# Hybrid encoder layer: mLSTM, gated mixing, convolutional FFN with Strassen-type products

A Trainium2 kernel in Tile, and a series of changes to it. Each change is traced through the code, then its result is given.

The kernel computes one encoder layer: projections, an mLSTM branch beside a gated spatial branch, an output projection with layer norm, then a convolutional feed-forward block and a second layer norm. The fp32 operands of the projections and of the feed-forward block are split into a high and a low F32R part, and `mm3` or an equivalent loop forms three TensorE matmuls per product; the larger products use seven-product block schemes. Weights pass through a ring of five `WH`/`WL` slots, where `done`, `done_elem` and `done_step` prepare the operand ten elements ahead. PSUM holds two tags of four banks, `mm` and `sm`, and `tmp` rotates small SBUF tiles. Data dependencies on buffers and slots order ScalarE, VectorE, GpSimd, TensorE and the DMAs; the last product runs under `tc.manual_schedule()`.

## The inputs

The reference program's inputs, by name, type and shape:

~~~text
x: float32 [1, 1024, 1024]
w_in: float32 [1, 1024, 2568]
b_igate: float32 [1, 4]
b_fgate: float32 [1, 4]
qk_conv_w: float32 [1, 4, 512]
qk_conv_b: float32 [1, 512]
sgu_w: float32 [1, 4, 128, 128]
sgu_b: float32 [1, 4, 128]
sgu_ln_g: float32 [1, 4, 128]
sgu_ln_b: float32 [1, 4, 128]
mh_norm_g: float32 [1, 4, 128]
w_out: float32 [1, 1024, 1024]
ln1_g: float32 [1, 1024]
ln1_b: float32 [1, 1024]
ffn_w_up: float32 [1, 1024, 5632]
ffn_conv_w: float32 [1, 3, 2816]
ffn_conv_b: float32 [1, 2816]
ffn_w_down: float32 [1, 2816, 1024]
ln2_g: float32 [1, 1024]
ln2_b: float32 [1, 1024]
~~~

## The kernel

This version passes the check below. Parts that the changes do not touch are left out, as marked.

~~~python
from contextlib import ExitStack
import concourse.bass as bass
import concourse.tile as tile
from concourse import mybir
from concourse._compat import with_exitstack
from concourse.masks import make_identity
F32 = mybir.dt.float32
F32R = mybir.dt.float32r
AF = mybir.ActivationFunctionType
ALU = mybir.AluOpType
PSUM = bass.MemoryType.PSUM
DRAM = bass.MemoryType.DRAM
P = 128
D = 1024
T = 1024
NT = T // P
NK = D // P
NF = 22
NC = NF // 2
H = 4
DK = 64
DV = 128
EPS = 1e-5
ALPHA = 2.0 ** 0.25
KSCALE = DK ** -0.5
NSW = 5
NWARM = 6
NRAW = 4
SLOT = 1040
@with_exitstack
def hybrid_encoder_layer(ctx, tc, xT, x, w_qk, w_vg, w_au, w_av, w_o, w_out, w_up, w_down,
# ... lines 32 to 34 left out
    pool = ctx.enter_context(tc.tile_pool(name="static", bufs=1))
    tmp = ctx.enter_context(tc.tile_pool(name="tmp", bufs=2))
    psum = ctx.enter_context(tc.tile_pool(name="psum", bufs=4, space=PSUM))
    dpool = ctx.enter_context(tc.tile_pool(name="dram", bufs=1, space=DRAM))
    XH = [pool.tile([P, NK, 512], F32R, name=f"XH{i}") for i in range(2)]
    XL = [pool.tile([P, NK, 512], F32R, name=f"XL{i}") for i in range(2)]
    WH = [pool.tile([P, SLOT], F32R, name=f"WH{i}") for i in range(NSW)]
    WL = [pool.tile([P, SLOT], F32R, name=f"WL{i}") for i in range(NSW)]
    RW = pool.tile([P, NRAW * SLOT // 2], F32, name="RW")
    RAW = [RW[:, i * (SLOT // 2):(i + 1) * (SLOT // 2)] for i in range(NRAW)]
    AP_ = [pool.tile([P, 2064], F32, name=f"AP{i}") for i in range(2)]
    ACC = [AP_[i // 2][:, (i % 2) * 1032:(i % 2) * 1032 + 1032] for i in range(4)]
    ACC += [pool.tile([P, 1032 if i < 6 else 1024], F32, name=f"ACC{i}") for i in range(4, 8)]
    QK, U = ACC[0:4], ACC[4:8]
    JJ = pool.tile([P, 2048], F32R, name="JJ")
    J = [JJ[:, i * 1024:(i + 1) * 1024] for i in range(2)]
    V = [pool.tile([P, 1032], F32, name=f"V{i}") for i in range(4)]
    late = {3: V[0], 9: V[2], 10: V[3]}
    fcw = pool.tile([P, 3 * NF], F32, name="fcw")
    fcb = pool.tile([P, NF], F32, name="fcb")
    gates = pool.tile([P, 2, NT, H], F32, name="gates")
    ectx, eright = ExitStack(), ExitStack()
    early = ectx.enter_context(tc.tile_pool(name="early", bufs=1))
    earlyr = eright.enter_context(tc.tile_pool(name="earlyr", bufs=1, side="right"))
    TXE = [early.tile([P, NK, 512], F32R, name=f"TXE{i}") for i in range(2)]
    T3E = earlyr.tile([P, 4, 512], F32R, name="T3E")
    mctx, rctx, fpool_r = ExitStack(), ExitStack(), ExitStack()
    def mmps(name="mm"):
        return psum.tile([P, 512], F32, name="mm")
    def smps():
        return psum.tile([P, 512], F32, name="sm")
    def split_hi(hi, src):
        nc.scalar.copy(hi, src)
    def split_lo(lo, src, hi):
        nc.vector.tensor_tensor(lo, src, hi.bitcast(F32), op=ALU.subtract)
    chunks = []
    def add(ap, n):
        chunks.append((ap, n))
        return len(chunks) - 1
# ... lines 74 to 76 left out
    c_vg = [add(lambda n: load_vg(n - c_vg[0]), 1040) for _ in range(7)]
    c_av = [add(w_av[j], 1024) for j in range(4)]
    c_o = [add(w_o[j], 1024) for j in range(4)]
    c_out = [add(w_out[k * P:(k + 1) * P, :], 1024) for k in range(4)]
    NMIX = len(chunks)
    E0 = 2 * NMIX
    E1 = E0 + 7 * NF
    nraw = 0
    def load_part(n, lo, hi, first=False):
        nonlocal nraw
        raw = RAW[nraw % NRAW][:, 0:hi - lo]
        nraw += 1
        h, l = WH[n % NSW][:, lo:hi], WL[n % NSW][:, lo:hi]
        if first:
            load_x(0, 0, U)
            for a, b in ((0, P), (P, hi - lo)):
                nc.sync.dma_start(raw[:, a:b], chunks[n][0][:, lo + a:lo + b])
                split_hi(h[:, a:b], raw[:, a:b])
                split_lo(l[:, a:b], raw[:, a:b], h[:, a:b])
            return
        nc.sync.dma_start(raw, chunks[n][0][:, lo:hi])
        if n < 4:
            split_hi(h, raw)
            split_lo(l, raw, h)
            return
        with tc.high_priority():
            split_hi(h, raw)
            split_lo(l, raw, h)
    def load(n):
        if n < NMIX and callable(chunks[n][0]):
            chunks[n][0](n)
        elif n < NMIX:
            cols = chunks[n][1]
            load_part(n, 0, cols // 2)
            load_part(n, cols // 2, cols)
        else:
            prep(2 * n)
    ASEQ = [(p, j) for p in range(2) for j in ("S2", "S3", "A22", "S1", "S4")]
    asrc = {}
    def load_as(i):
        for q in range(2):
            p, name = ASEQ[2 * i + q]
            if name == "S2":
                a11, a12, a21, a22 = (RW[:, j * 512:(j + 1) * 512] for j in range(4))
                for j in range(2):
                    nc.sync.dma_start(RW[:, j * 1024:(j + 1) * 1024], w_au[2 * p + j])
                s3 = tmp.tile([P, 512], F32, name="t2", bufs=4)
                nc.vector.tensor_tensor(s3, a11, a21, op=ALU.subtract)
                nc.vector.tensor_tensor(a21, a21, a22, op=ALU.add)
                nc.vector.tensor_tensor(a11, a21, a11, op=ALU.subtract)
                nc.vector.tensor_tensor(a12, a12, a11, op=ALU.subtract)
                asrc.update(S2=a11, S3=s3, A22=a22, S1=a21, S4=a12)
            split(2 * (c_as[0] + i) + q, asrc[name])
    VPRODS = ("P2", "P1", "P5", "P6", "P3", "P7", "P4")
    nvr = 0
    def load_vg(j):
        name = VPRODS[j]
        def raw_vg(f, k, i, dst=None):
            nonlocal nvr
            if dst is None:
                dst = RAW[nvr % 2]
                nvr += 1
            nc.sync.dma_start(dst, w_vg[f, k, :, i * 520:(i + 1) * 520])
            return dst
        for i in range(2):
# ... lines 142 to 152 left out
            elif name == "P3":
                src = raw_vg(0, 1, i)
                nc.vector.tensor_tensor(src, src, ch, op=ALU.subtract)
            elif name == "P7":
                src, other = raw_vg(0, 0, i), raw_vg(1, 0, i)
                nc.vector.tensor_tensor(src, src, other, op=ALU.subtract)
            else:
                src = raw_vg(1, 1, i)
            n = c_vg[j] % NSW
# ... lines 162 to 164 left out
    def elem(e, n=1):
        s_, o = (e // 2) % NSW, (e % 2) * 512
        return WH[s_][:, o:o + n * 512], WL[s_][:, o:o + n * 512]
    EARLY = 3
    SEQ = [(p, j) for p in range(EARLY) for j in (0, 1)] + [(p, j) for p in range(EARLY) for j in range(2, 7)]
    SEQ += [(p, j) for p in range(EARLY, NF) for j in range(7)]
    POS = {pj: E0 + i for i, pj in enumerate(SEQ)}
    GU = RW[:, 0:2048]
    def raw_of(p, j, n=1):
        if j in (0, 1):
            return (late[3] if p == 1 else RW)[:, j * 512:(j + n) * 512]
        if j == 6:
            return RW[:, 1536:2048]
        return AP_[0][:, (j - 2) * 512:(j - 2 + n) * 512]
    def load_up(p, parts=(0, 1)):
        for i in parts:
            nc.sync.dma_start(GU[:, i * 1024:(i + 1) * 1024], w_up[p, i])
    def sums(p):
        a11, a12, s2, s1, s3, s4, a22 = (raw_of(p, j) for j in range(7))
        a21 = RW[:, 1024:1536]
        nc.vector.tensor_tensor(s1, a21, a22, op=ALU.add)
        nc.vector.tensor_tensor(s2, s1, a11, op=ALU.subtract)
        nc.vector.tensor_tensor(s3, a11, a21, op=ALU.subtract)
        nc.vector.tensor_tensor(s4, a12, s2, op=ALU.subtract)
    def runs(s, left=False):
        if s >= 7 * NC:
            return []
        if s == 7 * NC - 1:
            return [(s, 1)] if left else []
        return [(s, 2)] if s // NC == (s + 1) // NC else [(s, 1), (s + 1, 1)]
    PRODS = ("P2", "P1", "P5", "P6", "P3", "P7", "P4")
    TSRC = {"P1": (0, 0), "P5": (0, 1), "P6": (1, 1), "P3": (1, 1), "P7": (0, 0), "P2": (1, 0), "P4": (1, 0)}
    wdn = w_down.rearrange("(c q p) d -> q p c d", q=2, p=P)
    TR = [late[9][:, 0:1024], late[10][:, 0:1024], RW[:, 0:1024], RW[:, 1024:2048]]
    ntr = 0
    def load_t(dst, name, c, n):
        q, hf = TSRC[name]
        nc.sync.dma_start(dst, wdn[q][:, c:c + n, hf * 512:hf * 512 + 512])
    def prep_t(s, n):
        nonlocal ntr
        name, c = PRODS[s // NC], s % NC
        ch = chain[0][:, c * 512:(c + n) * 512] if chain else None
        if name == "P1":
            raw = ch
        else:
            raw = TR[ntr % 4][:, 0:n * 512]
            ntr += 1
        load_t(raw.rearrange("p (c d) -> p c d", c=n), name, c, n)
        if name in ("P5", "P6", "P7", "P4"):
            if name in ("P5", "P6"):
                nc.vector.tensor_tensor(ch, raw, ch, op=ALU.subtract)
                raw = ch
            elif name == "P7":
                nc.vector.tensor_tensor(raw, ch, raw, op=ALU.subtract)
            else:
                nc.vector.tensor_tensor(raw, raw, ch, op=ALU.subtract)
        wh, wl = t_op(s, n)
        split_hi(wh, raw)
        split_lo(wl, raw, wh)
    def t_op(s, n=1):
        return (JJ[:, 0:512], JJ[:, 512:1024]) if s == 7 * NC - 1 else elem(E1 + s, n)
    chain = []
    def split(e, src, n=1):
        wh, wl = elem(e, n)
        split_hi(wh, src)
        split_lo(wl, src, wh)
    def prep(e):
        if e >= E1:
            for s, n in runs(e - E1):
                prep_t(s, n)
            return
        i = e - E0
        two = SEQ[i:i + 2]
        if i == 0:
            load_up(0)
        if two[0][0] == two[1][0] and two[0][1] in (0, 2, 3, 4):
            p, j = two[0]
            if j == 2 and p > 0:
                sums(p)
            split(e, raw_of(p, j, 2), 2)
            return
        for q, (p, j) in enumerate(two):
            if j == 2 and p > 0:
                sums(p)
            split(e + q, raw_of(p, j))
            if j == 6 and p + 1 < NF:
                load_up(p + 1)
    def done_elem(e):
        if e % 2 == 1:
            prep(e - 1 + 2 * NSW)
    def done(n):
        if n + NSW < NMIX + 3:
            load(n + NSW)
    def wv(n, a):
        return (WH[n % NSW][:, 0:chunks[n][1]].rearrange("p (a b) -> p a b", a=a),
                WL[n % NSW][:, 0:chunks[n][1]].rearrange("p (a b) -> p a b", a=a))
    nc.vector.memset(ACC[3][:, 0:P], 0.0)
    warm = smps()
    for _ in range(NWARM):
        nc.tensor.matmul(warm[:, 0:P], ACC[3][:, 0:P], ACC[3][:, 0:P], start=True, stop=True)
    def load_x(k, hf, stage):
        raw = stage[k // 2][:, (k % 2) * 512:(k % 2) * 512 + 512]
        nc.sync.dma_start(raw, xT[k * P:(k + 1) * P, hf * 512:(hf + 1) * 512])
        if k == 0 and hf == 0:
            nc.vector.tensor_copy(XH[hf][:, k, :], raw)
        else:
            split_hi(XH[hf][:, k, :], raw)
        split_lo(XL[hf][:, k, :], raw, XH[hf][:, k, :])
# ... lines 273 to 281 left out
    ident = pool.tile([P, P], F32, name="ident")
    make_identity(nc, ident)
    negh = pool.tile([P, H], F32, name="negh")
    nc.gpsimd.memset(negh, -0.5)
    qkcw = pool.tile([P, 16], F32, name="qkcw")
    nc.sync.dma_start(qkcw, qk_cw)
    qkcb = pool.tile([P, 4], F32, name="qkcb")
    nc.sync.dma_start(qkcb, qk_cb)
    gbias = pool.tile([P, 2, H], F32, name="gbias")
    nc.sync.dma_start(gbias[:, 0, :], b_i.partition_broadcast(P))
    nc.sync.dma_start(gbias[:, 1, :], b_f.partition_broadcast(P))
    sgb = pool.tile([P, 2, H], F32, name="sgb")
    nc.sync.dma_start(sgb[:, 0, :], sgu_g)
    nc.sync.dma_start(sgb[:, 1, :], sgu_be)
    def rstd_of(var, n):
        ve = tmp.tile([P, n], F32, name=f"ve{n}")
        nc.vector.tensor_scalar(ve, var, EPS, None, op0=ALU.add)
        rs = tmp.tile([P, n], F32, name=f"rs{n}")
        nc.gpsimd.tensor_tensor(rs, ve, negh[:, 0:n], op=ALU.pow)
        return rs
    for f in range(4):
        nc.gpsimd.memset(QK[f][:, 0:3], 0.0)
    def mm3(ps, lh, ll, rh, rl, first, last, more=False):
        nc.tensor.matmul(ps, lh, rh, start=first, stop=False, skip_group_check=more)
        nc.tensor.matmul(ps, lh, rl, start=False, stop=False, skip_group_check=more)
        nc.tensor.matmul(ps, ll, rh, start=False, stop=last, skip_group_check=more)
    XOPE = {"B11": (XH[0][:, 0:4, :], XL[0][:, 0:4, :]), "B21": (XH[0][:, 4:8, :], XL[0][:, 4:8, :]),
# ... lines 309 to 311 left out
    def split_to(xop, k, src):
        s3 = src[:, 0:1024].rearrange("p (k t) -> p k t", k=2)
        split_hi(xop[0][:, k:k + 2, :], s3)
        split_lo(xop[1][:, k:k + 2, :], s3, xop[0][:, k:k + 2, :])
    def x_sums(i):
        b11, b21, b12, b22 = U[i][:, 0:1024], U[2 + i][:, 0:1024], V[i][:, 0:1024], V[2 + i][:, 0:1024]
        nc.vector.tensor_tensor(b22, b22, b12, op=ALU.subtract)
        split_to(XOPE["T3"], 2 * i, b22)
        nc.vector.tensor_tensor(b12, b12, b11, op=ALU.subtract)
        nc.vector.tensor_tensor(b11, b22, b11, op=ALU.add)
        split_to(XOPE["T2"], 2 * i, b11)
        nc.vector.tensor_tensor(b21, b21, b11, op=ALU.subtract)
        split_to(XOPE["T4"], 2 * i, b21)
# ... lines 325 to 332 left out
    for f in range(4):
        fs = slice(f * P, (f + 1) * P)
        ps = mmps()
        for k in range(NK):
            wh, wl = wv(c_qk[k // 2], 2)
            mm3(ps, wh[:, k % 2, fs], wl[:, k % 2, fs], XH[1][:, k, :], XL[1][:, k, :], k == 0, k == NK - 1)
            if f == 3 and k % 2 == 1:
                done(c_qk[k // 2])
        nc.scalar.copy(QK[f][:, 515:1027], ps)
        for o in (0, 512):
            ct = tmp.tile([P, 512], F32, name="t2", bufs=4)
            nc.scalar.activation(ct, QK[f][:, o + 3:o + 515], AF.Identity, bias=qkcb[:, f:f + 1], scale=qkcw[:, f * 4 + 3:f * 4 + 4])
            for j in (2, 1, 0):
                nc.vector.scalar_tensor_tensor(ct, QK[f][:, o + j:o + j + 512], qkcw[:, f * 4 + j:f * 4 + j + 1], ct,
                                               op0=ALU.mult, op1=ALU.add)
            nc.scalar.activation(QK[f][:, o:o + 512], ct, AF.Silu)
        if f == 0:
            for i in range(2):
                x_sums(i)
    for i in range(2):
        split_to(XOPE["T1"], 2 * i, V[i])
    uv = [s_[:, 0:1024].rearrange("p (c h i) -> p c h i", c=2, h=H) for s_ in U]
    def u_out(f, hf, src):
        for i in range(2):
            nc.scalar.activation(uv[2 * hf + i][:, :, f, :], src[:, i * 256:(i + 1) * 256].rearrange("p (c t) -> p c t", c=2), AF.Gelu)
    def a_product(ps, e, name, first):
        wh, wl = (w.rearrange("p (k f) -> p k f", k=4) for w in elem(e))
        xh, xl = XOPE[name]
        for k in range(4):
            mm3(ps, wh[:, k, :], wl[:, k, :], xh[:, k, :], xl[:, k, :], first and k == 0, k == 3, not first)
        if e % 2 == 1:
            done(e // 2)
    def half():
        return tmp.tile([P, 512], F32, name="t2", bufs=4)
    ab = []
    for p in range(2):
        A, B, c11 = mmps(), smps(), half()
        ab.append(A)
        a_product(A, 2 * c_au[p], "B11", True)
# ... lines 372 to 375 left out
    for p in range(2):
        A, B, c12, z = ab[p], smps(), half(), half()
        e = 2 * c_as[0] + 5 * p
        a_product(A, e, "T2", False)
        nc.scalar.copy(c12, A)
        a_product(A, e + 1, "T3", False)
        nc.scalar.copy(z, A)
        a_product(A, e + 2, "T4", False)
        u_out(2 * p + 1, 0, A)
# ... lines 385 to 391 left out
    for i in (0, 1, 2, 3):
        nc.gpsimd.memset(vaug[i][:, :, :, DV:DV + 1], 1.0)
    def xs(t):
        ts_ = slice((t % 4) * P, (t % 4 + 1) * P)
        return XH[t // 4][:, :, ts_], XL[t // 4][:, :, ts_]
    def token_major(cset, t, width, ngrp, pss, last=NT - 1):
        xh, xl = xs(t)
        for k in range(NK):
            wh, wl = wv(cset[k // 2], 2)
            for lhs, rhs, i in ((xh, wh, 0), (xh, wl, 1), (xl, wh, 2)):
                for g in range(ngrp):
                    nc.tensor.matmul(pss[g][:, 0:width], lhs[:, k, :], rhs[:, k % 2, g * width:(g + 1) * width],
                                     start=(k == 0 and i == 0), stop=(k == NK - 1 and i == 2))
            if t == last and k % 2 == 1:
                done(cset[k // 2])
    def v_product(name, bank, first):
        n = c_vg[VPRODS.index(name)]
        wh, wl = (w[n % NSW][:, 0:1040].rearrange("p (k f) -> p k f", k=4) for w in (WH, WL))
        xh, xl = XOPE[VOP[name]]
        for t in range(4):
            ts_ = slice(t * P, (t + 1) * P)
            for k in range(4):
                mm3(bank[t][:, 0:260], xh[:, k, ts_], xl[:, k, ts_], wh[:, k, :], wl[:, k, :], first and k == 0, k == 3, not first)
        done(n)
    VOP = {"P1": "B11", "P2": "B21", "P3": "B22", "P4": "T4", "P5": "T1", "P6": "T2", "P7": "T3"}
    def v_take(bank, th, g, fresh):
        for i in range(4):
            t = 4 * th + i
            v = vaug[t // 2][:, t % 2, 2 * g:2 * g + 2, 0:DV]
            new = bank[i][:, 0:256].rearrange("p (h d) -> p h d", h=2)
            if fresh:
                nc.scalar.copy(v, new)
            else:
                nc.vector.tensor_tensor(v, v, new, op=ALU.add)
            nc.vector.tensor_tensor(gates[:, g, t, :], bank[i][:, 256:260], gbias[:, g, :] if fresh else gates[:, g, t, :], op=ALU.add)
    A, B = [mmps() for _ in range(4)], [smps() for _ in range(4)]
# ... lines 428 to 431 left out
    B = [smps() for _ in range(4)]
# ... lines 433 to 449 left out
    mix = mctx.enter_context(tc.tile_pool(name="mix", bufs=1, reuse_waits="tile"))
    mtmp = rctx.enter_context(tc.tile_pool(name="mtmp", bufs=2, side="right", reuse_waits="tile"))
    Y = [mix.tile([P, 1024], F32, name=f"Y{i}") for i in range(2)]
    M = [mix.tile([P, 1024], F32, name=f"M{i}") for i in range(2)]
    SC = mix.tile([P, 1024], F32, name="SC")
    mhg = mix.tile([P, 512], F32, name="mhg")
# ... lines 456 to 461 left out
    ones = mix.tile([P, P], F32, name="ones")
    nc.gpsimd.memset(ones, 1.0)
    R = NT * H
    g0 = M[1]
    def gt(i):
        return g0[0:R, i * P:(i + 1) * P]
    ge = mix.tile([R, 4], F32, name="ge")
    rows = mix.tile([P, 2 * R], F32, name="rows")
    mrow = mix.tile([P, R + H], F32, name="mrow")
    dec = mix.tile([P, R], F32, name="dec")
    decp = mix.tile([P, NT, 2], F32, name="decp")
    dg = mix.tile([R, 2, R], F32, name="dg")
    mcol = mix.tile([R, 2], F32, name="mcol")
    scr = dpool.tile([2, NT, H, P], F32, name="scr")
    x1d = dpool.tile([NT, P, D], F32, name="x1d")
    sd = dpool.tile([7, NC, P, 512], F32, name="sd")
    ctok = mix.tile([P, 3, NT, H], F32, name="ctok")
# ... lines 479 to 481 left out
    wib = [mix.tile([P, 4, 2, P], F32, name=f"wib{i}") for i in range(2)]
# ... lines 483 to 530 left out
    def gates_2():
        tp2 = smps()
        for i, s_ in enumerate((uu, bm, kv)):
            nc.tensor.transpose(tp2[:, i * R:(i + 1) * R], s_, ident[0:R, 0:R])
        nc.vector.tensor_copy(ctok.rearrange("p a c h -> p (a c h)"), tp2[:, 0:3 * R])
        for i in range(2):
            for q in range(2):
                for f in range(2):
                    nc.sync.dma_start(wib[i][q * 64:(q + 1) * 64, :, f, :], scr[1, 4 * i:4 * i + 4, 2 * f + q, :].partition_broadcast(64))
    Cst = None
    yv = [s_[:, 0:1024].rearrange("p (c h d) -> p c h d", c=2, h=H) for s_ in (Y[0], Y[1], V[0], V[1])]
    def load_m(p):
        mt = M[p % 2][:, 0:1024]
        nc.sync.dma_start(mt, scr[0, 2 * p:2 * p + 2].rearrange("c h t -> (c h t)").partition_broadcast(P))
        m3 = mt.rearrange("p (a t) -> p a t", t=P)
        nc.gpsimd.affine_select(out=m3, in_=m3, pattern=[[0, 2 * H], [1, P]], compare_op=ALU.is_ge, fill=1.0e30,
                                base=0, channel_multiplier=-1)
    def exp_m(p):
        m3 = M[p % 2][:, 0:1024].rearrange("p (a t) -> p a t", t=P)
        for a in range(2 * H):
            nc.scalar.activation(m3[:, a, :], m3[:, a, :], AF.Exp, bias=ctok[:, 0, 2 * p + a // H, a % H:a % H + 1], scale=-1.0)
    stS, Cs = {}, {}
    def va_of(c):
        return vaug[c // 2][:, c % 2]
    def scores(c):
# ... lines 556 to 563 left out
        for q in range(2):
            ps = pss[q]
            s_ = mtmp.tile([P, 2, P], F32, name=f"st{q}")
# ... lines 567 to 570 left out
        if c < NT - 1:
# ... lines 572 to 574 left out
            kw = mtmp.tile([P, H, DK], F32, name="kw")
# ... lines 576 to 578 left out
        if c > 0:
            qw = mtmp.tile([P, 2, P], F32, name="qw")
# ... lines 581 to 585 left out
    def outputs(c):
        st, kw, qw = stS.pop(c)
        va = va_of(c)
        if c < NT - 1:
# ... lines 590 to 594 left out
            Cn = Cs[c + 1] = mtmp.tile([P, 2, DV + 1], F32, name="Cst")
# ... lines 596 to 601 left out
        den = tmp.tile([P, 2, 2], F32, name="den")
        bst = tmp.tile([P, H, 6], F32, name="bst")
        mv = tmp.tile([P, H, 2], F32, name="mv")
# ... lines 605 to 623 left out
        rr = tmp.tile([P, H], F32, name="rr")
        nc.vector.tensor_tensor(rr, den4, ctok[:, 1, c, :], op=ALU.max)
        nc.vector.reciprocal(rr, rr)
        ff = tmp.tile([P, H], F32, name="ff")
# ... lines 628 to 632 left out
    def finish(c):
        mv, rr, rs = fin.pop(c)
        ff = tmp.tile([P, H], F32, name="ff")
        nc.vector.tensor_tensor(ff, rs, rr, op=ALU.mult)
        nb = tmp.tile([P, H], F32, name="nb")
        nc.vector.scalar_tensor_tensor(nb, mv[:, :, 0], -1.0, ff, op0=ALU.mult, op1=ALU.mult)
        for h in range(H):
            y = yv[c // 2][:, c % 2, h, :]
            nc.scalar.activation(y, y, AF.Identity, bias=nb[:, h:h + 1], scale=ff[:, h:h + 1])
    unit = 0
    FIRST = 5
    def mlstm_step():
        nonlocal unit
        if unit == 0:
            gates_0()
        elif unit == 1:
            gates_1()
        elif unit == 2:
            gates_2()
            load_m(0)
            load_m(1)
        elif unit == 3:
            exp_m(0)
            exp_m(1)
        c = unit - FIRST
        if 2 <= c <= NT + 1:
            finish(c - 2)
        if 1 <= c <= NT:
            outputs(c - 1)
        if 0 <= c < NT:
            scores(c)
        if c in (2, 4):
            exp_m(c // 2 + 1)
        unit += 1
    def gated(c):
        vg = vgs.pop(c)
        pg = smps()
        for h in range(H):
            nc.tensor.matmul(pg[:, h * P:(h + 1) * P], vg[:, h, :], swT[:, h, :], start=True, stop=True)
        sv = vg.rearrange("p h d -> p (h d)")
        for h in range(H):
            hs = slice(h * P, (h + 1) * P)
            nc.vector.scalar_tensor_tensor(sv[:, hs], pg[:, hs], sgb[:, 0, h:h + 1], sbb[:, hs], op0=ALU.mult, op1=ALU.add)
        uc = uv[c // 2][:, c % 2].rearrange("p h i -> p (h i)")
        nc.vector.tensor_tensor(uc, uc, sv, op=ALU.mult)
    vgs, vst = {}, {}
    def vnorm(c):
        vg, (mv, rs) = vgs[c], vst.pop(c)
        for h in range(H):
            nc.vector.tensor_scalar(vg[:, h, :], vg[:, h, :], mv[:, h, 0:1], rs[:, h:h + 1], op0=ALU.subtract, op1=ALU.mult)
    def gate_bias():
        pr = smps()
        nc.tensor.matmul(pr, ones, swT.rearrange("p h i -> p (h i)"), start=True, stop=True)
        for h in range(H):
            hs = slice(h * P, (h + 1) * P)
            nc.vector.scalar_tensor_tensor(sbb[:, hs], pr[:, hs], sgb[:, 1, h:h + 1], sbb[:, hs], op0=ALU.mult, op1=ALU.add)
    for c in range(NT):
        ps = mmps()
        token_major(c_av, c, 512, 1, [ps])
        if c == 0:
            gate_bias()
        if c >= 2:
            gated(c - 2)
        if c >= 1:
            vnorm(c - 1)
        mlstm_step()
        vg = vgs[c] = tmp.tile([P, H, P], F32, name="t2", bufs=4)
        nc.scalar.activation(vg.rearrange("p h d -> p (h d)"), ps, AF.Gelu)
        bst = tmp.tile([P, H, 6], F32, name="bst2")
        mv = tmp.tile([P, H, 2], F32, name="mv2")
        for h in range(H):
            nc.vector.bn_stats(bst[:, h, :], vg[:, h, :])
            nc.vector.bn_aggr(mv[:, h, :], bst[:, h, :])
        vst[c] = (mv, rstd_of(mv[:, :, 1], H))
    WX = [[w[0].rearrange("p k t -> p (k t)")[:, j * 1024:(j + 1) * 1024] for j in range(4)] for w in (XH, XL)]
    def load_wx(j):
        nonlocal nraw
        for hf in range(2):
            cs = slice(hf * 512, hf * 512 + 512)
            raw = RAW[nraw % NRAW][:, 0:512]
            nraw += 1
            nc.sync.dma_start(raw, w_out[(4 + j) * P:(5 + j) * P, cs])
            split_hi(WX[0][j][:, cs], raw)
            split_lo(WX[1][j][:, cs], raw, WX[0][j][:, cs])
    for t in range(NT):
# ... lines 718 to 726 left out
        og = tmp.tile([P, 512], F32, name="t2", bufs=4)
# ... lines 728 to 732 left out
    jp = fpool_r.enter_context(tc.tile_pool(name="jp", bufs=1, side="right", reuse_waits="tile"))
    T3L = jp.tile([P, 4, 512], F32R, name="T3L")
    J += [T3L.rearrange("p k t -> p (k t)")[:, i * 1024:(i + 1) * 1024] for i in range(2)]
    acc = [a[:, 0:1024] for a in ACC]
    def yj(i):
        return J[i % 4][:, 0:512], J[i % 4][:, 512:1024]
    def prep_y(t):
        ya, yb = yj(2 * t), yj(2 * t + 1)
        src = uv[t // 2][:, t % 2].rearrange("p h i -> p (h i)")
        split_hi(ya[0], src)
        split_lo(ya[1], src, ya[0])
        pt = smps()
        for h in range(H):
            nc.tensor.transpose(pt[:, h * P:(h + 1) * P], yv[t // 2][:, t % 2, h, :], ident)
        split_hi(yb[0], pt)
        split_lo(yb[1], pt, yb[0])
        return ya, yb
    def proj(t, ys, pss, ks_):
        for k in ks_:
            yh, yl = ys[k // 4]
            if k < 4:
                wh, wl = WH[c_out[k] % NSW], WL[c_out[k] % NSW]
            else:
                wh, wl = WX[0][k - 4], WX[1][k - 4]
            ks = slice((k % 4) * P, (k % 4 + 1) * P)
            for l_, r_, i in ((yh, wh, 0), (yh, wl, 1), (yl, wh, 2)):
                for g in range(2):
                    nc.tensor.matmul(pss[g], l_[:, ks], r_[:, g * 512:(g + 1) * 512], start=(k == 0 and i == 0),
                                     stop=(k == 7 and i == 2))
            if t == NT - 1 and k < 4:
                done(c_out[k])
    lng = [late[9][:, 0:1024], late[10][:, 0:1024]]
    nc.sync.dma_start(lng[0], ln1_g.partition_broadcast(P))
    nc.sync.dma_start(lng[1], ln1_b.partition_broadcast(P))
    def stats(a, pieces):
        bst = tmp.tile([P, len(pieces), 6], F32, name=f"lst{len(pieces)}")
        for i, (lo, hi) in enumerate(pieces):
            nc.vector.bn_stats(bst[:, i, :], a[:, lo:hi])
        return bst
    def moments(bst):
        mv = tmp.tile([P, 2], F32, name="lmv")
        nc.vector.bn_aggr(mv, bst.rearrange("p a b -> p (a b)"))
        return mv
    HALVES = ((0, 512), (512, 1024))
    def shift_of(mv, rs):
        nb = tmp.tile([P, 1], F32, name="lnb")
        nc.vector.tensor_scalar(nb, mv[:, 0:1], rs, -1.0, op0=ALU.mult, op1=ALU.mult)
        return nb
    def ln_dve(a, lng, mv):
        nc.vector.scalar_tensor_tensor(a, a, mv[:, 0:1], lng[0], op0=ALU.subtract, op1=ALU.mult)
        rs = rstd_of(mv[:, 1:2], 1)
        nc.vector.scalar_tensor_tensor(a, a, rs, lng[1], op0=ALU.mult, op1=ALU.add)
    def normalise(t, rs, nb):
        nc.scalar.activation(acc[t], acc[t], AF.Identity, bias=nb, scale=rs)
    XOP = {"B11": (XH[1][:, 0:4, :], XL[1][:, 0:4, :]), "B21": (XH[1][:, 4:8, :], XL[1][:, 4:8, :]),
           "T1": (XH[0][:, 0:4, :], XL[0][:, 0:4, :]), "B22": (XH[0][:, 4:8, :], XL[0][:, 4:8, :])}
    late_puts = {"TX": [], "X1": [], "T3": []}
    def x1T(t):
        ts_ = slice((t % 4) * P, (t % 4 + 1) * P)
        raw = acc[t] if t < NT - 1 else lng[0]
        a3 = raw.rearrange("p (k t) -> p k t", k=NK)
        for g in range(2):
            pt = smps()
            for i in range(4):
                k = g * 4 + i
                nc.tensor.transpose(pt[:, i * P:(i + 1) * P], acc[t][:, k * P:(k + 1) * P], ident)
            nc.scalar.copy(raw[:, g * 512:(g + 1) * 512], pt)
        def put(xh, xl, src):
            split_hi(xh[:, :, ts_], src)
            split_lo(xl[:, :, ts_], src, xh[:, :, ts_])
# ... lines 803 to 806 left out
        t3 = tmp.tile([P, 512], F32, name="t2", bufs=4).rearrange("p (k t) -> p k t", k=4)
# ... lines 808 to 814 left out
    def puts(kind):
        for f in late_puts[kind]:
            f()
        late_puts[kind].clear()
    ys = prep_y(0)
    for t in range(NT):
        nc.sync.dma_start(acc[t], x[t * P:(t + 1) * P, :])
        pss = [mmps(), mmps()]
        if t == NT - 1:
            nc.sync.dma_start(late[3][:, 0:1024], w_up[1, 0])
            sums(0)
            load_up(2, (0,))
        proj(t, ys, pss, range(4))
        nys = prep_y(t + 1) if t < NT - 1 else None
        if t == NT - 2:
            mctx.close()
            fctx = ExitStack()
            ffn = fctx.enter_context(tc.tile_pool(name="ffn", bufs=1, reuse_waits="tile"))
            TX24 = [ffn.tile([P, NK, 512], F32R, name=f"TX{i}") for i in range(2)]
            XOP.update(T2=[w[:, 0:4, :] for w in TX24], T4=[w[:, 4:8, :] for w in TX24],
                       T3=(JJ.rearrange("p (k t) -> p k t", k=4), T3L))
        if t >= NT - 2:
            puts("TX")
        proj(t, ys, pss, (4, 5))
        if t >= 1:
            x1T(t - 1)
        if t >= NT - 2:
            puts("TX")
        proj(t, ys, pss, (6, 7))
        ys = nys
        for g in range(2):
            a = acc[t][:, g * 512:(g + 1) * 512]
            nc.vector.scalar_tensor_tensor(a, a, ALPHA, pss[g], op0=ALU.mult, op1=ALU.add)
        ln_dve(acc[t], lng, moments(stats(acc[t], HALVES)))
        nc.sync.dma_start(x1d[t], acc[t])
    puts("X1")
    GR, Z = [V[1], ACC[4], ACC[5]], [V[0][:, 0:512], V[0][:, 512:1024]]
    nc.sync.dma_start(fcw, f_cw)
    nc.sync.dma_start(fcb, f_cb)
    for g in GR:
        nc.gpsimd.memset(g[:, 0:2], 0.0)
    def product(ps, e, name, first):
        wh, wl = (w.rearrange("p (k f) -> p k f", k=4) for w in elem(e))
        xh, xl = XOP[name]
        for k in range(4):
            mm3(ps, wh[:, k, :], wl[:, k, :], xh[:, k, :], xl[:, k, :], first and k == 0, k == 3, not first)
        done_elem(e)
    banks = {}
    def first_products(p):
        gr = GR[p % 3]
        A, B = mmps(), smps()
        banks[p] = A
        product(A, POS[p, 0], "B11", True)
        nc.scalar.copy(gr[:, 2:514], A)
        product(B, POS[p, 1], "B21", True)
        nc.vector.tensor_tensor(gr[:, 2:514], gr[:, 2:514], B, op=ALU.add)
    def conv(p, hf):
        gr, o = GR[p % 3], hf * 512
        ct = tmp.tile([P, 512], F32, name="t2", bufs=4)
        nc.scalar.activation(ct, gr[:, 2 + o:514 + o], AF.Identity, bias=fcb[:, p:p + 1], scale=fcw[:, 3 * p + 2:3 * p + 3])
        for j in (1, 0):
            nc.vector.scalar_tensor_tensor(ct, gr[:, o + j:o + j + 512], fcw[:, 3 * p + j:3 * p + j + 1], ct,
                                           op0=ALU.mult, op1=ALU.add)
        nc.scalar.activation(ct, ct, AF.Gelu)
        return ct
    def other_products(p):
        gr, z, A, C = GR[p % 3], Z[p % 2], banks.pop(p), mmps()
        product(A, POS[p, 2], "T2", False)
        nc.scalar.copy(gr[:, 514:1026], A)
        product(C, POS[p, 3], "T1", True)
        nc.scalar.copy(z, C)
        h0 = conv(p, 0)
        product(A, POS[p, 4], "T3", False)
        nc.vector.tensor_tensor(z, z, A, op=ALU.add)
        product(C, POS[p, 5], "B22", False)
        nc.vector.tensor_tensor(gr[:, 514:1026], gr[:, 514:1026], C, op=ALU.add)
        h1 = conv(p, 1)
        c = p // 2
        e0, e1 = (AP_[1][:, (c % 2) * 1024 + i * 512:(c % 2) * 1024 + i * 512 + 512] for i in range(2))
        if p % 2 == 0:
            nc.vector.tensor_tensor(e1, h1, z, op=ALU.mult)
            product(A, POS[p, 6], "T4", False)
            nc.vector.tensor_tensor(e0, h0, A, op=ALU.mult)
            put_s("P1", c, e0)
            nc.vector.tensor_tensor(SB["P7"], e0, e1, op=ALU.subtract)
            put_s("P7", c, SB["P7"])
            return
        nc.vector.tensor_tensor(h1, h1, z, op=ALU.mult)
        put_s("P4", c, h1)
        nc.vector.tensor_tensor(SB["P5"], e1, h1, op=ALU.add)
        put_s("P5", c, SB["P5"])
        nc.vector.tensor_tensor(SB["P6"], SB["P5"], e0, op=ALU.subtract)
        put_s("P6", c, SB["P6"])
        product(A, POS[p, 6], "T4", False)
        nc.vector.tensor_tensor(h0, h0, A, op=ALU.mult)
        put_s("P2", c, h0)
        nc.vector.tensor_tensor(SB["P3"], h0, SB["P6"], op=ALU.subtract)
        put_s("P3", c, SB["P3"])
    SB = {n: ACC[6 + i // 2][:, (i % 2) * 512:(i % 2) * 512 + 512] for i, n in enumerate(("P5", "P6", "P7", "P3"))}
    def put_s(name, c, src):
        nc.sync.dma_start(sd[PRODS.index(name), c], src)
    nsr = 0
    def s_slot(s, n):
        return tuple(x[1 - s % 16 // 8][:, s % 8:s % 8 + n, :] for x in (XH, XL))
    def load_s(s0):
        nonlocal nsr
        for s, n in runs(s0, True):
            raw = SR[nsr % len(SR)][:, 0:n * 512].rearrange("p (c t) -> p c t", c=n)
            nsr += 1
            nc.sync.dma_start(raw, sd[s // NC, s % NC:s % NC + n].rearrange("c p t -> p c t"))
            sh, sl = s_slot(s, n)
            split_hi(sh, raw)
            split_lo(sl, raw, sh)
    def step(j, c, bank, t, first, cols=slice(0, 512)):
        s = j * NC + c
        th, tl = t_op(s)
        sh, sl = (w[:, 0, t * P:(t + 1) * P] for w in s_slot(s, 1))
        mm3(bank[:, cols], sh, sl, th[:, cols], tl[:, cols], first and c == 0, c == NC - 1, not first)
    def done_step(j, c):
        s = j * NC + c
        done_elem(E1 + s)
        if s == 6 * NC - 1:
            prep_t(7 * NC - 1, 1)
        if s % 2 == 1:
            load_s(s + 15)
    HEAD = 2
    def down_product(name, bank, first, between=None):
        j = PRODS.index(name)
        for c in range(NC if name != "P4" else HEAD):
            if c == 4 and between:
                between()
            for t in range(4 if name != "P4" else 3):
                step(j, c, bank[t], t, first)
            done_step(j, c)
    def take(bank, rows, col, fresh):
        for t in range(4):
            a = acc[rows * 4 + t][:, col * 512:col * 512 + 512]
            if fresh:
                nc.vector.scalar_tensor_tensor(a, a, ALPHA, bank[t], op0=ALU.mult, op1=ALU.add)
            else:
                nc.vector.tensor_tensor(a, a, bank[t], op=ALU.add)
    def half_stats(rows, col):
        for t in range(rows * 4, rows * 4 + 4):
            nc.vector.bn_stats(LS[:, t, col, :], acc[t][:, col * 512:col * 512 + 512])
    def moments_of(t, n):
        mv = tmp.tile([P, 2], F32, name="lmv")
        nc.vector.bn_aggr(mv, LS[:, t, 0:n, :].rearrange("p a b -> p (a b)"))
        return mv
    def affine(t, eng, queue):
        nc.vector.tensor_tensor(acc[t], acc[t], lng[0], op=ALU.mult)
        eng.tensor_tensor(acc[t], acc[t], lng[1], op=ALU.add)
        queue.dma_start(out[t * P:(t + 1) * P, :], acc[t])
    def centre(t):
        mv = moments_of(t, 2)
        rs = rstd_of(mv[:, 1:2], 1)
        normalise(t, rs, shift_of(mv, rs))
    def down_all():
        def fetch(rows, col):
            for t in range(rows * 4, rows * 4 + 4):
                nc.sync.dma_start(acc[t][:, col * 512:col * 512 + 512], x1d[t, :, col * 512:col * 512 + 512])
        A, C = [mmps() for _ in range(4)], [smps() for _ in range(4)]
        down_product("P2", C, True, lambda: fetch(0, 0))
# ... lines 977 to 980 left out
        C = [smps() for _ in range(4)]
# ... lines 982 to 987 left out
        half_stats(0, 1)
        for t in range(4):
            centre(t)
            affine(t, nc.gpsimd, nc.sync)
        down_product("P7", A, False)
        C = [smps() for _ in range(4)]
        with tc.manual_schedule():
            down_end(A, C)
    def down_end(A, C):
        j = PRODS.index("P4")
        take(A, 1, 1, False)
        down_product("P4", C, True)
        half_stats(1, 1)
        take(A, 1, 0, True)
        for t in range(3):
            for c in range(HEAD, NC):
                step(j, c, C[t], t, True)
            if t == 2:
                affine(5, nc.gpsimd, nc.sync)
            a = acc[4 + t][:, 0:512]
            nc.vector.tensor_tensor(a, a, C[t], op=ALU.add)
            nc.vector.bn_stats(LS[:, 4 + t, 0, :], a)
            centre(4 + t)
            if t == 1:
                affine(4, nc.gpsimd, nc.sync)
        t, a = NT - 1, acc[NT - 1]
        for i, (cols, bank) in enumerate(((slice(0, 256), C[3]), (slice(256, 512), mmps()))):
            for c in range(NC):
                step(j, c, bank, 3, True, cols)
            if i == 1:
                affine(6, nc.vector, nc.sync)
            nc.vector.tensor_tensor(a[:, cols], a[:, cols], bank[:, cols], op=ALU.add)
            nc.vector.bn_stats(LS[:, t, 2 * i, :], a[:, cols])
        mv = moments_of(t, 3)
        rs = rstd_of(mv[:, 1:2], 1)
        nc.vector.scalar_tensor_tensor(a, a, mv[:, 0:1], lng[0], op0=ALU.subtract, op1=ALU.mult)
        for (lo, hi), q in zip(((0, 512), (512, 1024)), (nc.scalar, nc.sync)):
            nc.vector.scalar_tensor_tensor(a[:, lo:hi], a[:, lo:hi], rs, lng[1][:, lo:hi], op0=ALU.mult, op1=ALU.add)
            q.dma_start(out[t * P:(t + 1) * P, lo:hi], a[:, lo:hi])
    for e in range(E0 + 6, E0 + 2 * NSW, 2):
        prep(e)
    first_products(0)
    with tc.high_priority():
        x1T(NT - 1)
        puts("TX")
        puts("X1")
    first_products(1)
    puts("T3")
    first_products(2)
    for p in range(NF):
        if p >= EARLY:
            first_products(p)
        if p == NF - 1:
            SR = [AP_[0][:, i * 1024:(i + 1) * 1024] for i in range(2)]
# ... lines 1042 to 1046 left out
    dn = ctx.enter_context(tc.tile_pool(name="dn", bufs=1, reuse_waits="tile"))
    SR = [dn.tile([P, 1024], F32, name=f"SR{i}") for i in range(3)]
    chain.append(dn.tile([P, NC * 512], F32, name="chain"))
    lng = [dn.tile([P, 1024], F32, name=f"LN{i}") for i in range(2)]
    LS = dn.tile([P, NT, 3, 6], F32, name="LS")
    for s in range(8, 16, 2):
        load_s(s)
    nc.sync.dma_start(lng[0], ln2_g.partition_broadcast(P))
    nc.sync.dma_start(lng[1], ln2_b.partition_broadcast(P))
    down_all()
def kernel(**inputs):
# ... lines 1058 to 1064 left out
    def pairs(cols):
        w = w_k[:, :, cols]
        return c(w.reshape(4, 2, P, -1).transpose(0, 2, 1, 3).reshape(4, P, -1))
# ... lines 1068 to 1096 left out
    aps = {n: nc.dram_tensor(f"in_{n}_dram", a.shape, mybir.dt.from_np(a.dtype), kind="ExternalInput").ap()
           for n, a in arrays.items()}
    out = nc.dram_tensor("out_0_dram", (T, D), F32, kind="ExternalOutput").ap()
# ... lines 1100 to 1104 left out
~~~

## The check

Each version is built for the chip and then run in the instruction-level simulator with its race detector on. The run must end, and the outputs must be finite and agree with the reference within bounds. A version can fail by a data race (a PSUM bank conflict among them), a semaphore race, a deadlock, NaN or inf, wrong values, a read of memory that it has not written, or a refusal by the build. The simulator fills memory that was never written with NaN and refuses most reads of bytes that still belong to an earlier tile. Tile gives a tile its slot at its first write; tiles of one tag take their slots in the order in which the code first writes them, while other ready work may be reordered; a deadlock over slots is found when the kernel is built.

## Change 1, to the kernel above

~~~diff
--- before.py
+++ after.py
@@ -773,14 +773,13 @@
         mv = tmp.tile([P, 2], F32, name="lmv")
         nc.vector.bn_aggr(mv, bst.rearrange("p a b -> p (a b)"))
         return mv
-    HALVES = ((0, 512), (512, 1024))
     def shift_of(mv, rs):
         nb = tmp.tile([P, 1], F32, name="lnb")
         nc.vector.tensor_scalar(nb, mv[:, 0:1], rs, -1.0, op0=ALU.mult, op1=ALU.mult)
         return nb
     def ln_dve(a, lng, mv):
+        rs = rstd_of(mv[:, 1:2], 1)
         nc.vector.scalar_tensor_tensor(a, a, mv[:, 0:1], lng[0], op0=ALU.subtract, op1=ALU.mult)
-        rs = rstd_of(mv[:, 1:2], 1)
         nc.vector.scalar_tensor_tensor(a, a, rs, lng[1], op0=ALU.mult, op1=ALU.add)
     def normalise(t, rs, nb):
         nc.scalar.activation(acc[t], acc[t], AF.Identity, bias=nb, scale=rs)
@@ -842,16 +841,19 @@
             puts("TX")
         proj(t, ys, pss, (6, 7))
         ys = nys
-        for g in range(2):
-            a = acc[t][:, g * 512:(g + 1) * 512]
-            nc.vector.scalar_tensor_tensor(a, a, ALPHA, pss[g], op0=ALU.mult, op1=ALU.add)
-        ln_dve(acc[t], lng, moments(stats(acc[t], HALVES)))
+        with tc.high_priority() if t == NT - 1 else ExitStack():
+            bst = tmp.tile([P, 2, 6], F32, name="lst2")
+            for g in range(2):
+                a = acc[t][:, g * 512:(g + 1) * 512]
+                nc.vector.scalar_tensor_tensor(a, a, ALPHA, pss[g], op0=ALU.mult, op1=ALU.add)
+                nc.vector.bn_stats(bst[:, g, :], a)
+            ln_dve(acc[t], lng, moments(bst))
         nc.sync.dma_start(x1d[t], acc[t])
     puts("X1")
-    GR, Z = [V[1], ACC[4], ACC[5]], [V[0][:, 0:512], V[0][:, 512:1024]]
+    GR, Z = [V[1], ACC[4], ACC[5], V[2]], [V[0][:, 0:512], V[0][:, 512:1024]]
     nc.sync.dma_start(fcw, f_cw)
     nc.sync.dma_start(fcb, f_cb)
-    for g in GR:
+    for g in GR[:3]:
         nc.gpsimd.memset(g[:, 0:2], 0.0)
     def product(ps, e, name, first):
         wh, wl = (w.rearrange("p (k f) -> p k f", k=4) for w in elem(e))
~~~

The change moves `rstd_of` ahead of the first operation in `ln_dve`, takes `bn_stats` per half beside the residual add, raises the priority of the last token tile, and appends `V[2]` to `GR`. Two things are to be checked: whether the `tmp` slots and `pss` banks are free in write order under the raised priority, and whether the indexing of `GR` leaves `V[2]` to `lng[0]`.

Tags `lst2`, `lmv`, `ve1` and `rs1` have two slots each, and each `t` writes one tile of each. Their last readers are `bn_aggr`, the `tensor_scalar` and `pow` in `rstd_of`, and the two `scalar_tensor_tensor` operations of the same `t`. A t = 7 tile therefore waits for the t = 5 tile, whose readers need nothing from t = 7. `pss` takes two of four `mm` banks per `t`; `prep_y` and `x1T` draw `smps()`. For its slots the t = 7 pair waits for the t = 5 adds.

The raised priority moves only ready work, and each add still waits for its matmuls. Each `bn_stats` follows the add of its own half, and `bn_aggr` reads both records. The first `scalar_tensor_tensor` writes `a`, not `mv`, so the earlier `rstd_of` gives the same `rs`.

`first_products`, `conv` and `other_products` index `GR[p % 3]`, which is 0 to 2. The memset loop stops at `GR[:3]`. No printed line uses entry 3, so `GR` leaves `V[2]` to `lng[0]`.

Verdict: it passes the check.

Result: the version passed the check.

## Change 2, on top of change 1

This one passes the check and is taken as given; a later change starts from it.

~~~diff
--- before.py
+++ after.py
@@ -95,7 +95,7 @@
                 split_lo(l[:, a:b], raw[:, a:b], h[:, a:b])
             return
         nc.sync.dma_start(raw, chunks[n][0][:, lo:hi])
-        if n < 4:
+        if n < 4 or n >= c_out[0]:
             split_hi(h, raw)
             split_lo(l, raw, h)
             return
@@ -113,14 +113,19 @@
             prep(2 * n)
     ASEQ = [(p, j) for p in range(2) for j in ("S2", "S3", "A22", "S1", "S4")]
     asrc = {}
+    def au_raw(p):
+        return (V[2], V[3]) if p else (RW[:, 0:1024], RW[:, 1024:2048])
+    def load_au_raw(p):
+        for j in range(2):
+            nc.sync.dma_start(au_raw(p)[j][:, 0:1024], w_au[2 * p + j])
     def load_as(i):
         for q in range(2):
             p, name = ASEQ[2 * i + q]
             if name == "S2":
-                a11, a12, a21, a22 = (RW[:, j * 512:(j + 1) * 512] for j in range(4))
-                for j in range(2):
-                    nc.sync.dma_start(RW[:, j * 1024:(j + 1) * 1024], w_au[2 * p + j])
-                s3 = tmp.tile([P, 512], F32, name="t2", bufs=4)
+                a11, a12, a21, a22 = (t[:, j * 512:(j + 1) * 512] for t in au_raw(p) for j in range(2))
+                if p == 0:
+                    load_au_raw(0)
+                s3 = U[3][:, p * 512:(p + 1) * 512]
                 nc.vector.tensor_tensor(s3, a11, a21, op=ALU.subtract)
                 nc.vector.tensor_tensor(a21, a21, a22, op=ALU.add)
                 nc.vector.tensor_tensor(a11, a21, a11, op=ALU.subtract)
@@ -349,6 +354,7 @@
         if f == 0:
             for i in range(2):
                 x_sums(i)
+            load_au_raw(1)
     for i in range(2):
         split_to(XOPE["T1"], 2 * i, V[i])
     uv = [s_[:, 0:1024].rearrange("p (c h i) -> p c h i", c=2, h=H) for s_ in U]
@@ -394,9 +400,11 @@
     def xs(t):
         ts_ = slice((t % 4) * P, (t % 4 + 1) * P)
         return XH[t // 4][:, :, ts_], XL[t // 4][:, :, ts_]
-    def token_major(cset, t, width, ngrp, pss, last=NT - 1):
+    def token_major(cset, t, width, ngrp, pss, last=NT - 1, between=None):
         xh, xl = xs(t)
         for k in range(NK):
+            if k == 2 and between:
+                between()
             wh, wl = wv(cset[k // 2], 2)
             for lhs, rhs, i in ((xh, wh, 0), (xh, wl, 1), (xl, wh, 2)):
                 for g in range(ngrp):
@@ -688,14 +696,14 @@
             nc.vector.scalar_tensor_tensor(sbb[:, hs], pr[:, hs], sgb[:, 1, h:h + 1], sbb[:, hs], op0=ALU.mult, op1=ALU.add)
     for c in range(NT):
         ps = mmps()
-        token_major(c_av, c, 512, 1, [ps])
+        token_major(c_av, c, 512, 1, [ps], between=mlstm_step if c == 0 else None)
         if c == 0:
             gate_bias()
         if c >= 2:
             gated(c - 2)
         if c >= 1:
             vnorm(c - 1)
-        mlstm_step()
+            mlstm_step()
         vg = vgs[c] = tmp.tile([P, H, P], F32, name="t2", bufs=4)
         nc.scalar.activation(vg.rearrange("p h d -> p (h d)"), ps, AF.Gelu)
         bst = tmp.tile([P, H, 6], F32, name="bst2")
@@ -764,11 +772,6 @@
     lng = [late[9][:, 0:1024], late[10][:, 0:1024]]
     nc.sync.dma_start(lng[0], ln1_g.partition_broadcast(P))
     nc.sync.dma_start(lng[1], ln1_b.partition_broadcast(P))
-    def stats(a, pieces):
-        bst = tmp.tile([P, len(pieces), 6], F32, name=f"lst{len(pieces)}")
-        for i, (lo, hi) in enumerate(pieces):
-            nc.vector.bn_stats(bst[:, i, :], a[:, lo:hi])
-        return bst
     def moments(bst):
         mv = tmp.tile([P, 2], F32, name="lmv")
         nc.vector.bn_aggr(mv, bst.rearrange("p a b -> p (a b)"))
@@ -850,10 +853,10 @@
             ln_dve(acc[t], lng, moments(bst))
         nc.sync.dma_start(x1d[t], acc[t])
     puts("X1")
-    GR, Z = [V[1], ACC[4], ACC[5], V[2]], [V[0][:, 0:512], V[0][:, 512:1024]]
+    GR, Z = [V[1], ACC[4], ACC[5]], [V[0][:, 0:512], V[0][:, 512:1024]]
     nc.sync.dma_start(fcw, f_cw)
     nc.sync.dma_start(fcb, f_cb)
-    for g in GR[:3]:
+    for g in GR:
         nc.gpsimd.memset(g[:, 0:2], 0.0)
     def product(ps, e, name, first):
         wh, wl = (w.rearrange("p (k f) -> p k f", k=4) for w in elem(e))
@@ -935,8 +938,6 @@
     def done_step(j, c):
         s = j * NC + c
         done_elem(E1 + s)
-        if s == 6 * NC - 1:
-            prep_t(7 * NC - 1, 1)
         if s % 2 == 1:
             load_s(s + 15)
     HEAD = 2
@@ -947,7 +948,8 @@
                 between()
             for t in range(4 if name != "P4" else 3):
                 step(j, c, bank[t], t, first)
-            done_step(j, c)
+            if name != "P7" or c < NC - 1:
+                done_step(j, c)
     def take(bank, rows, col, fresh):
         for t in range(4):
             a = acc[rows * 4 + t][:, col * 512:col * 512 + 512]
@@ -990,13 +992,15 @@
         half_stats(0, 1)
         for t in range(4):
             centre(t)
-            affine(t, nc.gpsimd, nc.sync)
+            affine(t, nc.vector, nc.sync)
         down_product("P7", A, False)
+        prep_t(7 * NC - 1, 1)
         C = [smps() for _ in range(4)]
         with tc.manual_schedule():
             down_end(A, C)
     def down_end(A, C):
         j = PRODS.index("P4")
+        done_step(j - 1, NC - 1)
         take(A, 1, 1, False)
         down_product("P4", C, True)
         half_stats(1, 1)
@@ -1005,13 +1009,16 @@
             for c in range(HEAD, NC):
                 step(j, c, C[t], t, True)
             if t == 2:
-                affine(5, nc.gpsimd, nc.sync)
+                affine(5, nc.vector, nc.sync)
             a = acc[4 + t][:, 0:512]
             nc.vector.tensor_tensor(a, a, C[t], op=ALU.add)
             nc.vector.bn_stats(LS[:, 4 + t, 0, :], a)
             centre(4 + t)
             if t == 1:
-                affine(4, nc.gpsimd, nc.sync)
+                affine(4, nc.vector, nc.sync)
+                gp = [mmps(), mmps()]
+                for i in range(2):
+                    nc.scalar.copy(gp[i], lng[0][:, i * 512:(i + 1) * 512])
         t, a = NT - 1, acc[NT - 1]
         for i, (cols, bank) in enumerate(((slice(0, 256), C[3]), (slice(256, 512), mmps()))):
             for c in range(NC):
@@ -1022,8 +1029,10 @@
             nc.vector.bn_stats(LS[:, t, 2 * i, :], a[:, cols])
         mv = moments_of(t, 3)
         rs = rstd_of(mv[:, 1:2], 1)
-        nc.vector.scalar_tensor_tensor(a, a, mv[:, 0:1], lng[0], op0=ALU.subtract, op1=ALU.mult)
-        for (lo, hi), q in zip(((0, 512), (512, 1024)), (nc.scalar, nc.sync)):
+        for i in range(2):
+            ai = a[:, i * 512:(i + 1) * 512]
+            nc.vector.scalar_tensor_tensor(ai, ai, mv[:, 0:1], gp[i], op0=ALU.subtract, op1=ALU.mult)
+        for (lo, hi), q in zip(((0, 640), (640, 1024)), (nc.scalar, nc.sync)):
             nc.vector.scalar_tensor_tensor(a[:, lo:hi], a[:, lo:hi], rs, lng[1][:, lo:hi], op0=ALU.mult, op1=ALU.add)
             q.dma_start(out[t * P:(t + 1) * P, lo:hi], a[:, lo:hi])
     for e in range(E0 + 6, E0 + 2 * NSW, 2):
~~~

## Change 3, to the kernel above

~~~diff
--- before.py
+++ after.py
@@ -1009,7 +1009,10 @@
             nc.vector.bn_stats(LS[:, 4 + t, 0, :], a)
             centre(4 + t)
             if t == 1:
-                affine(4, nc.gpsimd, nc.sync)
+                affine(4, nc.vector, nc.sync)
+                gp = [mmps(), mmps()]
+                for i in range(2):
+                    nc.scalar.copy(gp[i], lng[0][:, i * 512:(i + 1) * 512])
         t, a = NT - 1, acc[NT - 1]
         for i, (cols, bank) in enumerate(((slice(0, 256), C[3]), (slice(256, 512), mmps()))):
             for c in range(NC):
@@ -1020,8 +1023,10 @@
             nc.vector.bn_stats(LS[:, t, 2 * i, :], a[:, cols])
         mv = moments_of(t, 3)
         rs = rstd_of(mv[:, 1:2], 1)
-        nc.vector.scalar_tensor_tensor(a, a, mv[:, 0:1], lng[0], op0=ALU.subtract, op1=ALU.mult)
-        for (lo, hi), q in zip(((0, 512), (512, 1024)), (nc.scalar, nc.sync)):
+        for i in range(2):
+            ai = a[:, i * 512:(i + 1) * 512]
+            nc.vector.scalar_tensor_tensor(ai, ai, mv[:, 0:1], gp[i], op0=ALU.subtract, op1=ALU.mult)
+        for (lo, hi), q in zip(((0, 640), (640, 1024)), (nc.scalar, nc.sync)):
             nc.vector.scalar_tensor_tensor(a[:, lo:hi], a[:, lo:hi], rs, lng[1][:, lo:hi], op0=ALU.mult, op1=ALU.add)
             q.dma_start(out[t * P:(t + 1) * P, lo:hi], a[:, lo:hi])
     for e in range(E0 + 6, E0 + 2 * NSW, 2):
~~~

The change runs `affine(4)` wholly on the vector engine, copies `lng[0]` into two `gp` banks, and splits the last tile's final normalisation differently. Two things are to be checked: whether both `gp` banks and the last `mmps()` get slots after the final reads of `A` under `manual_schedule`, and whether the two `gp` halves cover every column of `a` before the 640-column pieces read it.

`A` holds the four `mm` banks. Its last readers are the four operations of `take(A, 1, 0, True)`, which the code writes before the `t` loop. The `gp` tiles are first written at t == 1, by `nc.scalar.copy`, and the last `mmps()` is first written by the final tile's second `step` loop. `C` uses the `sm` tag. Three `mm` tiles follow `A`, four slots are free by then, and no reader of `A` needs `gp`. All three get a slot in written order.

The copies take columns 0:512 and 512:1024 of `lng[0]`, in fp32, one bank each. The new loop multiplies the same two ranges of `a`, so all 1024 columns are written. The piece 0:640 reads both ranges and 640:1024 reads the second; both follow the loop in the code and on their data. The Trainium skill's page "PSUM — Partial Sum Buffer" allows VectorE one tensor input from PSUM, and `gp[i]` is the only one here.

`affine(4, nc.vector, nc.sync)` follows `centre(4)`, and its multiply, add and DMA are chained through `acc[4]`.

Verdict: it passes the check.

Result: the version passed the check.

## Change 4, on top of change 2

~~~diff
--- before.py
+++ after.py
@@ -1000,7 +1000,6 @@
             down_end(A, C)
     def down_end(A, C):
         j = PRODS.index("P4")
-        done_step(j - 1, NC - 1)
         take(A, 1, 1, False)
         down_product("P4", C, True)
         half_stats(1, 1)
@@ -1009,7 +1008,7 @@
             for c in range(HEAD, NC):
                 step(j, c, C[t], t, True)
             if t == 2:
-                affine(5, nc.vector, nc.sync)
+                affine(5, nc.gpsimd, nc.sync)
             a = acc[4 + t][:, 0:512]
             nc.vector.tensor_tensor(a, a, C[t], op=ALU.add)
             nc.vector.bn_stats(LS[:, 4 + t, 0, :], a)
~~~

The change removes the call `done_step(j - 1, NC - 1)` from `down_end` and gives the add of `affine(5)` to `nc.gpsimd`. Two things are to be checked: whether every P4 `step` finds its own operand prepared in the `WH` and `WL` slots that `t_op` names, and whether the add on `acc[5]` is ordered between the vector multiply and the output DMA.

`down_product` skips `done_step` for P7 at c = 10, because of `if name != "P7" or c < NC - 1`. That call has s = 65, and it alone leads to `prep(E1 + 74)`, hence `prep_t(74, 2)`. P7's calls at s = 57, 59, 61 and 63 prepare 66 to 73. In P4, `done_step(6, 1)` reaches `runs(76)`, which is empty without `left`. `prep_t(7 * NC - 1, 1)` fills only `JJ`, for 76. With the line removed, nothing prepares 74 and 75.

`t_op(74)` and `t_op(75)` name the ring slot that 64 and 65 used ten elements earlier. These are the P7 operands for c = 9 and 10, fully written, so the reads are legal and finite. `step` then multiplies P4's stored activations for c = 8 and 9 by P7's weights, for all four token tiles of the lower rows.

The add of `affine(5)` is in order: it waits for the vector multiply on `acc[5]`, and the DMA waits for it. The first 512 columns of `acc[4]` to `acc[7]` take the false sums, and layer norm carries them into the output.

Verdict: it gives wrong values.

Result: the version gave wrong values.

~~~text
output 0 (1, 1024, 1024): relative error 2.562e-01 (under 2e-2 is asked for); farthest at (0, 773, 96): -67.21267700195312 for 6.901296615600586
~~~
